# A change to a kernel

A Trainium2 kernel in Tile. Each change is traced through the code before it is run; then its result is given, and at the end why.

## The inputs

From the reference program:

~~~python
D_MODEL = 1024
BATCH = 1
SEQ = 512
DEPTH = 2
N_HEADS = 16
HEAD_DIM = D_MODEL // N_HEADS
D_FF = -(-8 * D_MODEL // (3 * 256)) * 256
N_A_LAYERS = DEPTH // 2
N_B_LAYERS = DEPTH - N_A_LAYERS
BLOCK = 128
ROPE_THETA = 10000.0
NORM_EPS = 1e-6
DILATED_BRANCHES = ((128, 1), (512, 4), (2048, 16))
N_A_LAYERS_2 = DEPTH // 2
N_B_LAYERS_2 = DEPTH - N_A_LAYERS_2
HG_HEADS = 8
HG_DIM = D_MODEL // HG_HEADS
HG_CHUNK = 32
SW_Q_HEADS = 16
SW_KV_HEADS = 4
SW_HEAD_DIM = D_MODEL // SW_Q_HEADS
SW_GROUP = SW_Q_HEADS // SW_KV_HEADS
SW_WINDOW = 128
REL_BUCKETS = 32
REL_MAX_DIST = 128
FFN_DIM = 2816
CONV_WIDTH = 3
ALPHA = (2.0 * DEPTH) ** 0.25
BETA = (8.0 * DEPTH) ** -0.25
LN_EPS = 1e-5
RMS_EPS = 1e-6
_drawn_inputs = setup_inputs
def setup_inputs(seed=0):
    out = dict(first_inputs(seed))
    for name, value in second_inputs(seed + 1).items():
        if name != "x":
            out[name + "_2"] = value
    return out
def setup_inputs(seed=0):
    import zlib
    import numpy as np
    out = dict(_drawn_inputs(seed))
    spreads = {}
    factors = {'norm_mix': 3.402,
     'norm_kv': 8.0,
     'norm_ffn': 3.038,
     'norm_final': 2.821,
     'hgrn_lb_logits_2': 4.947,
     'hgrn_gnorm_w_2': 29.438,
     'swa_sinks_2': 31.274,
     'rel_bias_2': 4.545,
     'ffn_conv_b_2': 8.0}
    for name, (base, spread) in spreads.items():
        noise = np.random.default_rng([zlib.crc32(name.encode()), seed]).standard_normal(out[name].shape)
        drawn = base * np.exp(spread * noise) if base else spread * noise
        out[name] = __import__('jax').numpy.asarray(drawn.astype(out[name].dtype))
    for name, factor in factors.items():
        out[name] = (out[name] * factor).astype(out[name].dtype)
    return out
~~~

## The kernel

This version passes the check below. Parts that the changes do not touch are left out, as marked.

~~~python
import math
from itertools import chain
import numpy as np
import concourse.bass as bass
from concourse import mybir
F32 = mybir.dt.float32
F32R = mybir.dt.float32r
I32 = mybir.dt.int32
U8 = mybir.dt.uint8
AF = mybir.ActivationFunctionType
ALU = mybir.AluOpType
PSUM = bass.MemoryType.PSUM
P = 128
S = 512
KT = 8
FT = 22
CHUNKS = ((0, 8), (8, 7), (15, 7))
ALPHA = 4.0 ** 0.25
LATE = 4
# ... lines 20 to 25 stand in the diff
def plan():
    out = []
    def cols(w, m, ks=range(KT), gain=None):
        out.append((w, [(k, m) for k in ks], gain))
    def rows(w, c, gain=None):
        for k0 in (0, 4):
            out.append((w, [(k, cc) for k in range(k0, k0 + 4) for cc in (c, c + 1)], gain))
    def late_out(w):
        for m in range(8):
            cols(w, m, range(LATE))
        for m0 in range(0, 8, LATE_M):
            out.append((w, [(k, m) for m in range(m0, m0 + LATE_M) for k in range(LATE, KT)], None))
    def gated(wa, ca, wb, cb, wd):
        for f0, nf in CHUNKS:
            for f in range(f0, f0 + nf):
                cols(wa, ca + f)
                cols(wb, cb + f)
            for m in range(8):
                cols(wd, m, range(f0, f0 + nf))
    for s in range(4):
        for c in (0, 1):
            cols("qkv", 2 * s + c)
        for c in (0, 1):
            cols("qkv", 8 + 2 * s + c)
        rows("qkv", 16 + 2 * s)
    late_out("o_a")
    gated("gate0", 0, "up0", 0, "down0")
# ... lines 53 to 59 stand in the diff
    gated("gate1", 0, "up1", 0, "down1")
    for g in range(5):
        if g:
            rows("hg_in", 14 + 2 * g)
            for c in (0, 1):
                cols("hg_in", 22 + 2 * g + c)
        if g < 4:
            for part in (0, 8):
                for c in (0, 1):
                    cols("hg_in", part + 2 * g + c)
    late_out("hg_out")
    gated("fi0", 0, "fi0", FT, "fo0")
    cols("skv", 0)
    rows("skv", 2)
    cols("skv", 1)
    for m in range(8):
        cols("swq", m)
# ... lines 77 to 134 left out
def _lay_out(x, norm_mix, w_qkv_a, w_o_a, norm_kv, w_kv, w_q_b, w_o_b, norm_ffn, w_gate, w_up, w_down,
# ... lines 136 to 138 left out
    mats = {
        "qkv": w_qkv_a[0], "o_a": w_o_a[0], "kv": w_kv, "q_b": w_q_b[0], "o_b": w_o_b[0],
# ... lines 141 to 148 left out
    for i, (name, tiles, _) in enumerate(blocks):
        m = mats[name]
        for t, (k, c) in enumerate(tiles):
            w[i, :, t * P:(t + 1) * P] = m[k * P:(k + 1) * P, c * P:(c + 1) * P]
    rows = {
# ... lines 154 to 157 left out
    for l in (0, 1):
        rows[f"ln_mix_g{l}"], rows[f"ln_mix_b{l}"] = ln_mix_g_2[l], ln_mix_b_2[l]
        rows[f"ln_ffn_g{l}"], rows[f"ln_ffn_b{l}"] = ln_ffn_g_2[l], ln_ffn_b_2[l]
        rows[f"cb{l}"] = ffn_conv_b_2[l]
        for t in range(3):
            rows[f"cw{l}{t}"] = ffn_conv_w_2[l, t]
    v = np.zeros((P, NVEC), np.float32)
    for n, (o, wd) in VOFF.items():
        v[:, o:o + wd] = rows[n].reshape(wd, P).T
    return {
        "xT": np.ascontiguousarray(x[0].T.reshape(KT, P, S).transpose(1, 0, 2)),
# ... lines 169 to 174 left out
    def next(self):
        self.i += 1
        return self.items[self.i % len(self.items)]
class Prog:
    def __init__(self, tc, A, out, stop=None):
        self.tc, self.nc, self.A, self.out, self.stop = tc, tc.nc, A, out, stop
    def defer(self, f):
        self.pend.append(f)
    def flush(self):
        pend, self.pend = self.pend, []
        for f in pend:
            f()
    def mm(self, out, l, r, start, stop=False):
        self.nc.tensor.matmul(out, lhsT=l, rhs=r, start=start, stop=True, skip_group_check=True)
    def warm(self, n):
        for _ in range(n):
            self.mm(self.bank[0][:, 0:P], self.ones, self.ones, True)
# ... lines 192 to 197 left out
    def w_dma(self, i):
        if i >= len(self.blocks):
            return
        nc, (name, tiles, gain) = self.nc, self.blocks[i]
        n = len(tiles) * P
        st = self.ring.tile([P, 1024], F32, name="wst", bufs=2)
        nc.sync.dma_start(out=st[:, 0:n], in_=self.A["w"][i, :, 0:n])
        if gain:
            k0 = tiles[0][0]
            nk = len(set(k for k, _ in tiles))
            g = self.vec(gain)[:, k0:k0 + nk]
            v = st[:, 0:n].rearrange("p (k c) -> p k c", k=nk)
            nc.gpsimd.tensor_tensor(out=v, in0=v, in1=g.unsqueeze(2).to_broadcast([P, nk, n // nk]), op=ALU.mult)
        self.staged[i] = st
    def w_room(self, pool, n):
        self.rooms.append((pool.tile([P, 1024], F32R, name=f"whi{n}", bufs=1), pool.tile([P, 1024], F32R, name=f"wlo{n}", bufs=1)))
    def w_hi(self):
# ... lines 215 to 218 left out
        while self.n_dma <= i:
# ... lines 220 to 222 left out
        self.split[i] = self.rooms.pop(0)
        self.nc.scalar.activation(out=self.split[i][0][:, 0:n], in_=self.staged[i][:, 0:n], func=AF.Copy)
    def w_lo(self, eng=None):
# ... lines 226 to 230 left out
        st, (hi, lo) = self.staged.pop(i), self.split[i]
        (eng or self.nc.vector).tensor_tensor(out=lo[:, 0:n], in0=st[:, 0:n], in1=hi[:, 0:n].bitcast(F32), op=ALU.subtract)
        while self.n_dma <= i + 2:
# ... lines 234 to 238 left out
        assert self.blocks[i][0] == name and i < self.n_lo, (i, self.blocks[i][0], name)
        return self.split[i]
    def w_free(self, n=1):
        for _ in range(n):
            self.rooms.append(self.split.pop(min(self.split)))
    def w_done(self, n, evac):
        self.w_free(n)
        for _ in range(n):
            self.w_hi()
        evac()
        for _ in range(n):
            self.w_lo()
    def mm3(self, out, lh, ll, rh, rl, start):
# ... lines 252 to 258 stand in the diff
            self.mm3(bank, hi[:, c], lo[:, c], rhs[0][:, k, :], rhs[1][:, k, :], t == 0)
# ... lines 260 to 266 stand in the diff
        for t, k in enumerate(ks):
            c = slice(t * P, (t + 1) * P)
            for (hi, lo), bank in zip(wa, banks):
                self.mm3(bank, hi[:, c], lo[:, c], rhs[0][:, k, :], rhs[1][:, k, :], t == 0)
            if mid and k == 6:
                mid()
        self.w_done(len(names), lambda: [evac(bank) for bank, evac in zip(banks, evacs)])
        yield
    def first_cols(self, names, rhs, banks, evacs, scaled=None, late=False):
        none = lambda bank: None
        yield from self.cols_n(names[:2], range(KT), rhs, banks[:2], (none, none))
        third = self.cols(names[2], range(KT), rhs, banks[2], none)
# ... lines 279 to 281 left out
        yield from third
# ... lines 283 to 285 left out
        for bank, evac in zip(banks, evacs):
            evac(bank)
        self.flush()
    def rows(self, name, lhs, banks, evac, grain=16):
        wb = [self.w_next(name), self.w_next(name)]
        for i in range(4):
            if i % 2 == 0:
                bank = banks.next()
            out = bank[:, 256 * (i % 2):256 * (i % 2) + 256]
            ts = slice(i * P, (i + 1) * P)
            for k in range(KT):
                hi, lo = wb[k // 4]
                c = slice((k % 4) * 256, (k % 4 + 1) * 256)
                xh, xl = lhs[0][:, k, ts], lhs[1][:, k, ts]
                self.mm(out, xh, hi[:, c], k == 0 and i % 2 == 0)
                self.mm(out, xl, hi[:, c], False)
                self.mm(out, xh, lo[:, c], False)
                if (k + 1) % grain == 0 and (i % 2 == 0 or k + 1 < KT):
                    yield
            if i % 2:
                ev = lambda: (evac(i - 1, bank[:, 0:256]), evac(i, bank[:, 256:512]))
                if i == 3:
                    self.w_done(2, ev)
                else:
                    ev()
                yield
    def half_unit(self, blk, rhs, bank, own=False):
        hi, lo = blk
        def f(k, cs):
            c = slice(k * P, (k + 1) * P)
# ... lines 316 to 318 left out
    def late_a(self, name, rhs, banks, evac, grain=4):
        for m in range(8):
            yield from self.cols(name, range(LATE), rhs, banks.next(), lambda b, m=m: evac(m, b), grain)
    def late_b(self, name, rhs, banks, evac, n=8 // LATE_M):
        for m0 in range(0, n * LATE_M, LATE_M):
            blk = self.w_next(name)
            for j in range(LATE_M):
                bank = banks.next()
                u = self.late_unit(blk, j, rhs, bank)
                for k in range(KT - LATE):
                    u(k, slice(0, S))
                if j == LATE_M - 1:
                    self.w_done(1, lambda: evac(m0 + j, bank))
                else:
                    evac(m0 + j, bank)
            yield
        self.flush()
    def late_ln(self, name, rhs, banks):
        def evac(m, bank):
            self.add_alpha(m, bank)
            self.ln_shift(m, banks)
        yield from self.late_a(name, rhs, banks, evac, 2 if name == "swo" else 4)
    def late_end(self, name, rhs, g, b):
        run(self.late_b(name, rhs, Ring(self.bank[0:6]), self.ln_add, 1))
        blks = [self.w_next(name) for _ in range(3)]
        units = [(LATE_M + LATE_M * i + j, KT - LATE, lambda bank, i=i, j=j: self.late_unit(blks[i], j, rhs, bank))
# ... lines 345 to 347 left out
    def late_unit(self, blk, j, rhs, bank):
        hi, lo = blk
        def f(k, cs):
            t = (KT - LATE) * j + k
            c = slice(t * P, (t + 1) * P)
            self.mm3(bank[:, 0:cs.stop - cs.start], hi[:, c], lo[:, c], rhs[0][:, LATE + k, cs], rhs[1][:, LATE + k, cs], k == 0)
        return f
    def weave(self, lin, n_lin, side, n_side, lead=0):
        done = 0
        for _ in range(lead):
            next(lin, None)
        for j in range(n_lin):
            next(lin, None)
            while done < n_side * (j + 1) // n_lin:
                next(side, None)
# ... lines 363 to 371 stand in the diff
        for h in (0, 1):
            own, oth = slice(64 * h, 64 * h + 64), slice(64 - 64 * h, 128 - 64 * h)
            nc.scalar.activation(out=t["sk"][h][own], in_=src[own], func=AF.Copy)
            self.defer(lambda h=h, own=own, oth=oth: nc.vector.tensor_tensor(
                out=t["sk"][h][oth], in0=src[own], in1=t["sk"][h][own].bitcast(F32), op=ALU.subtract))
    def pair_q(self, t, src):
        nc = self.nc
        for h in (0, 1):
            own, oth = slice(64 * h, 64 * h + 64), slice(64 - 64 * h, 128 - 64 * h)
            nc.scalar.activation(out=t["sq"][h][own], in_=src[own], func=AF.Copy)
            nc.vector.tensor_copy(out=t["sq"][h][oth], in_=src[own])
            self.defer(lambda h=h, own=own: nc.vector.tensor_tensor(
                out=t["ql"][own], in0=src[own], in1=t["sq"][h][own].bitcast(F32), op=ALU.subtract))
    def scores(self, out, t, h, lhs, ks, qs, start):
        own = slice(64 * h, 64 * h + 64)
        a = (t["sk"][h][:, ks], t["sq"][h][:, qs]), (t["sk"][h][own, ks], t["ql"][own, qs])
        for i, (k, q) in enumerate(a):
            self.mm(out, *((k, q) if lhs == "k" else (q, k)), start and i == 0)
    def split_act(self, dst, j, src, gain=None):
        nc = self.nc
        hi, lo = dst[0][:, j, :], dst[1][:, j, :]
        if gain is None:
            nc.scalar.activation(out=hi, in_=src, func=AF.Copy)
            self.defer(lambda: nc.vector.tensor_tensor(out=lo, in0=src, in1=hi.bitcast(F32), op=ALU.subtract))
        else:
            nc.scalar.activation(out=hi, in_=src, func=AF.Copy, scale=gain)
            self.defer(lambda: nc.vector.scalar_tensor_tensor(out=lo, in0=src, scalar=gain, in1=hi.bitcast(F32),
                                                              op0=ALU.mult, op1=ALU.subtract))
    def square_sum(self, m, src, eng):
# ... lines 401 to 403 left out
        else:
            sq = self.tmp.tile([P, S], F32, name="sq", bufs=3)
            nc.scalar.activation(out=sq, in_=src, func=AF.Square)
            self.defer(lambda: eng.tensor_tensor(out=self.acc, in0=self.acc, in1=sq, op=ALU.add))
    def rms_prep(self, m, gain):
        self.split_act(self.xn, m, self.x[:, m, :], self.vec(gain, m) if gain else None)
        self.square_sum(m, self.x[:, m, :], self.nc.gpsimd)
    def rsqrt(self, y, v, t):
# ... lines 412 to 414 left out
        yield
        for _ in range(3):
            ve.tensor_tensor(out=t, in0=y, in1=y, op=ALU.mult)
            yield
            ve.scalar_tensor_tensor(out=t, in0=t, scalar=-0.5, in1=v, op0=ALU.mult, op1=ALU.mult)
            yield
            ve.scalar_tensor_tensor(out=y, in0=t, scalar=1.5, in1=y, op0=ALU.add, op1=ALU.mult)
            yield
    def rms_stats(self):
        nc, bk, sm = self.nc, self.bank[7], self.small
        for i in range(4):
            self.mm(bk[:, 2 * i:2 * i + 2], self.acc[:, i * P:(i + 1) * P], self.ones[:, 0:2], i == 0)
        nc.vector.tensor_scalar(out=sm[:, 0:4], in0=bk[:, 0:8:2], scalar1=1.0 / 1024, scalar2=1e-6,
                                op0=ALU.mult, op1=ALU.add)
        run(self.rsqrt(self.r_tok, sm[:, 0:4], sm[:, 4:8]))
# ... lines 430 to 432 left out
    def rms_bcast(self):
        bk = self.bank[7]
        for i in range(4):
            self.mm(bk[:, i * P:(i + 1) * P], self.ones, self.dg[:, i, :], i == 0)
        self.nc.scalar.activation(out=self.r_bc, in_=bk, func=AF.Copy)
    def ln_shift(self, m, banks):
        nc = self.nc
        if m == 1:
            bk = banks.next()
            self.mm(bk, self.mean_w, self.x[:, 0, :], True)
            nc.scalar.activation(out=self.r_bc, in_=bk, func=AF.Copy)
        for j in {0: (), 1: (0, 1)}.get(m, (m,)):
            nc.gpsimd.tensor_tensor(out=self.x[:, j, :], in0=self.x[:, j, :], in1=self.r_bc, op=ALU.subtract)
    def ln_add(self, m, bank, cs=slice(0, S), direct=False):
        nc, x, n = self.nc, self.x[:, m, cs], cs.stop - cs.start
        nc.vector.tensor_tensor(out=x, in0=x, in1=bank[:, 0:n], op=ALU.add)
        self.flush()
        if direct:
            sq = self.tmp.tile([P, S], F32, name="sq", bufs=3)[:, 0:n]
            nc.scalar.activation(out=sq, in_=x, func=AF.Square)
            self.direct = (x, sq)
# ... lines 454 to 458 left out
        else:
            nc.gpsimd.tensor_tensor(out=acc1, in0=acc1, in1=x, op=ALU.add)
            sq = self.tmp.tile([P, S], F32, name="sq", bufs=3)[:, 0:n]
            nc.scalar.activation(out=sq, in_=x, func=AF.Square)
            self.defer(lambda: nc.vector.tensor_tensor(out=acc, in0=acc, in1=sq, op=ALU.add))
    def ln_stats(self, hf):
        nc, ve, bk = self.nc, self.nc.vector, self.bank[7]
        for i in (0, 1):
            ts, td = slice((2 * hf + i) * P, (2 * hf + i + 1) * P), slice(i * P, (i + 1) * P)
            for c, acc in ((0, self.acc1), (2, self.acc)):
                self.mm(bk[:, 4 * i + c:4 * i + c + 2], acc[:, ts], self.avg, i + c == 0)
                if self.direct:
                    self.mm(bk[:, 4 * i + c:4 * i + c + 2], self.direct[c // 2][:, td], self.avg, False)
# ... lines 472 to 475 left out
        yield
        ve.tensor_tensor(out=t, in0=m_, in1=m_, op=ALU.mult)
        yield
        ve.scalar_tensor_tensor(out=v, in0=ms, scalar=1e-5, in1=t, op0=ALU.add, op1=ALU.subtract)
        yield
        yield from self.rsqrt(r, v, t)
# ... lines 482 to 484 left out
        yield
        for i in (0, 1):
            ve.tensor_scalar(out=self.dg2[:, 2 * hf + i, :], in0=self.ident, scalar1=m_[:, i:i + 1], scalar2=None, op0=ALU.mult)
        yield
    def ln_bcast(self, hf):
        bk = self.bank[6 + hf]
        for a, d in ((0, self.dg), (256, self.dg2)):
            for i in (0, 1):
                self.mm(bk[:, a + i * P:a + (i + 1) * P], self.ones, d[:, 2 * hf + i, :], a + i == 0)
        cs = slice(256 * hf, 256 * hf + 256)
        self.nc.scalar.activation(out=self.acc[:, cs], in_=bk[:, 0:256], func=AF.Copy)
        self.nc.scalar.activation(out=self.r_bc[:, cs], in_=bk[:, 256:512], func=AF.Copy)
    def ln_apply(self, hf):
        nc, (g, b, split) = self.nc, self.ln_args
        cs = slice(256 * hf, 256 * hf + 256)
        ts = {}
        def scale(m):
# ... lines 502 to 532 left out
        ring = Ring(self.bank[0:6])
# ... lines 534 to 560 left out
    def bridge(self, units, third, done, fill=()):
# ... lines 562 to 567 left out
        st = self.ln_stats(1)
# ... lines 569 to 580 left out
        for ks, us in ((range(1, 4), units[:2]), (range(4), units[2:]), (range(4, KT), units)):
            for k in ks:
# ... lines 583 to 593 left out
        run(rest)
        for k in range(KT):
# ... lines 596 to 600 left out
        for evac in done:
            self.w_hi()
            self.w_lo()
            evac()
    def ln_tail(self):
        rest, st = self.ln_rest, self.ln_stats(1)
        self.warm(6)
        for _ in range(3):
            next(rest)
        next(st)
        self.warm(14)
        for j, _ in enumerate(st):
# ... lines 613 to 615 left out
        run(rest)
        run(self.ln_apply(1))
    def add_res(self, m, bank):
        self.nc.vector.tensor_tensor(out=self.x[:, m, :], in0=self.x[:, m, :], in1=bank, op=ALU.add)
        self.flush()
    def add_alpha(self, m, bank):
        self.nc.vector.scalar_tensor_tensor(out=self.x[:, m, :], in0=self.x[:, m, :], scalar=ALPHA, in1=bank,
                                            op0=ALU.mult, op1=ALU.add)
        self.flush()
    def setup(self):
# ... lines 626 to 633 left out
        self.bank = [self.ps.tile([P, S], F32, name=f"bank{i}") for i in range(8)]
        self.vecs = f.tile([P, NVEC], F32, name="vecs")
        self.ident = f.tile([P, P], F32, name="ident")
        self.x = f.tile([P, KT, S], F32, name="x")
        self.xn = (f.tile([P, KT, S], F32R, name="xh"), f.tile([P, KT, S], F32R, name="xl"))
        nc.scalar.dma_start(out=self.vecs, in_=A["vecs"])
        nc.scalar.preload_act_table_set("natural_log_exp_and_others")
        for k in range(KT):
# ... lines 642 to 686 left out
    def rel_rows(self, heads):
        nc = self.nc
        for h in heads:
            bk = self.bank[3 + h % 2]
            self.mm(bk[:, 0:384], self.rel[:, h:h + 1].to_broadcast([33, P]), self.hot, True)
            r = self.tmp.tile([P, S], F32, name="sq", bufs=3)[:, 0:384]
            nc.scalar.activation(out=r, in_=bk[:, 0:384], func=AF.Copy)
            nc.sync.dma_start(out=self.A["rel_scratch"][h], in_=r)
    def stick(self):
        nc = self.nc
        lin, zr = Ring(self.bank[0:2] + self.bank[7:]), Ring(self.bank[2:6])
        with self.tc.tile_pool(name="stick", bufs=1) as pool:
            o = (pool.tile([P, KT, S], F32R, name="oh"), pool.tile([P, KT, S], F32R, name="ol"))
            identr, ntri = pool.tile([P, P], F32R, name="identr"), pool.tile([P, P], F32R, name="ntri")
            nones, causal = pool.tile([P, P], F32R, name="nones"), pool.tile([P, P], F32R, name="causal")
            consts = []
            for t, n in ((ntri, "ntri"), (causal, "causal")):
                e = pool.tile([P, S], F32, name="e", bufs=2)
                self.load_const(e[:, 0:P], n)
                consts.append((t, e[:, 0:P]))
            qk, vs = {}, {}
            def ev_q(s, c):
# ... lines 709 to 715 stand in the diff
                def f(bank):
                    t = self.tmp.tile([P, S], F32, name="sq", bufs=3)
                    nc.vector.tensor_tensor(out=t, in0=bank, in1=self.r_bc, op=ALU.mult)
                    self.pair_k(qk[2 * s + c], t)
                return f
            def ev_v(s):
                def f(i, bank):
                    nc.scalar.activation(out=vs[s][:, i, :], in_=bank, func=AF.Copy,
                                         scale=self.r_tok[:, i:i + 1])
                return f
            def group(s):
                vs[s] = pool.tile([P, 4, 256], F32, name="v", bufs=2)
                ev = [ev_q(s, 0), ev_q(s, 1), ev_k(s, 0), ev_k(s, 1)]
                if s == 0:
                    yield from self.first_cols(("qkv",) * 3, self.xn, self.bank[2:5], ev[:3], late=True)
                    nc.vector.tensor_copy(out=identr, in_=self.ident)
                    nc.vector.tensor_scalar(out=nones, in0=self.ones, scalar1=-1.0, scalar2=None, op0=ALU.mult)
# ... lines 733 to 740 stand in the diff
            UOFF, UW = (0, 384, 768), (384, 384, 512)
            JOFF = {2: 0, 3: 256, 1: 384, 0: 768}
            units = [(p, u) for p in range(8) for u in range(3)]
            st = {}
            def s1(p, u):
                if u == 0:
                    st[p] = [(pool.tile([P, 1280], F32R, name=f"sph{h}"), pool.tile([P, 1280], F32R, name=f"spl{h}"),
                              pool.tile([P, 1280], F32, name=f"w{h}")) for h in (0, 1)]
                banks = [zr.next(), zr.next()]
                st[p, u] = banks
                for n, (j, o0) in enumerate(UN[u]):
                    for h in (0, 1):
                        self.scores(banks[h][:, o0:o0 + S - P * j], qk[p], h, "k", slice(P * j, P * j + P), slice(P * j, S), n == 0)
                for n, (j, o0) in enumerate(UN[u]):
                    for h in (0, 1):
                        self.mm(banks[h][:, o0:o0 + P], identr, causal, False)
                W, off = UW[u], UOFF[u]
                es = st[p, u, "e"] = []
                for h in (0, 1):
                    e = pool.tile([P, S], F32, name="e", bufs=2)
                    nc.scalar.activation(out=e[:, 0:W], in_=banks[h][:, 0:W], func=AF.Abs)
                    nc.scalar.activation(out=e[:, 0:W], in_=e[:, 0:W], func=AF.Exp, scale=-1.0)
                    nc.scalar.activation(out=e[:, 0:W], in_=e[:, 0:W], func=AF.Ln, bias=1.0)
                    es.append(e)
            def s1b(p, u):
                W, off, banks = UW[u], UOFF[u], st[p, u]
                for h, e in enumerate(st.pop((p, u, "e"))):
                    sp = pool.tile([P, S], F32, name="sp", bufs=2)
                    nc.vector.scalar_tensor_tensor(out=sp[:, 0:W], in0=banks[h][:, 0:W], scalar=0.0, in1=e[:, 0:W],
                                                   op0=ALU.max, op1=ALU.add)
                    hi, lo, _ = st[p][h]
                    nc.vector.tensor_copy(out=hi[:, off:off + W], in_=sp[:, 0:W])
                    nc.vector.tensor_tensor(out=lo[:, off:off + W], in0=sp[:, 0:W], in1=hi[:, off:off + W].bitcast(F32),
                                            op=ALU.subtract)
            def s2(p, u):
                banks = st.pop((p, u))
                W, off = UW[u], UOFF[u]
                for h in (0, 1):
                    for j, o0 in UN[u]:
                        for part in (0, 1):
                            sp = st[p][h][part]
                            n = S - P * j
                            self.mm(banks[h][:, o0:o0 + n], ntri, sp[:, JOFF[j]:JOFF[j] + n], False)
                            for jj in range(j + 1, 4):
                                n = S - P * jj
                                b0 = o0 + P * (jj - j)
                                self.mm(banks[h][:, b0:b0 + n], nones, sp[:, JOFF[jj]:JOFF[jj] + n], False)
                for h in (0, 1):
                    nc.scalar.activation(out=st[p][h][2][:, off:off + W], in_=banks[h][:, 0:W], func=AF.Exp)
            def s3(p):
                v = vs[p // 2]
                ob = self.bank[6]
                for n, j in enumerate((0, 1, 2, 3)):
                    for h in (0, 1):
                        hv = (2 * (p % 2) + h) * 64
                        self.mm(ob[64 * h:64 * h + 64, P * j:S], v[:, j, hv:hv + 64],
                                st[p][h][2][:, JOFF[j]:JOFF[j] + S - P * j], n == 0)
                nc.scalar.activation(out=o[0][:, p, :], in_=ob, func=AF.Copy)
                nc.vector.tensor_tensor(out=o[1][:, p, :], in0=ob, in1=o[0][:, p, :].bitcast(F32), op=ALU.subtract)
# ... lines 800 to 807 left out
            def steps(a, b):
                for t in range(a, b):
                    step(t)
                    yield
            run(group(0))
            for s in range(1, 4):
                self.weave(chain(values(s - 1), group(s)), 12, steps(6 * s - 6, 6 * s), 6)
            self.weave(chain(values(3), self.late_a("o_a", o, lin, self.add_res)), 4 + LATE_N, steps(18, 26), 8)
            def fin(m, bank):
                self.add_res(m, bank)
                self.rms_prep(m, "norm_ffn0")
            run(self.late_b("o_a", o, Ring(self.bank[0:6]), fin))
    def swiglu(self, l, gain_next):
        nc = self.nc
        lin = Ring(self.bank[0:6])
        with self.tc.tile_pool(name="ffn", bufs=1) as pool:
            h = (pool.tile([P, 8, S], F32R, name="hh"), pool.tile([P, 8, S], F32R, name="hl"))
            hold = {}
            def ev_g(bank):
# ... lines 827 to 830 left out
                self.flush()
# ... lines 832 to 838 left out
            for ci, (f0, nf) in enumerate(CHUNKS):
                evs = [e for i in range(nf) for e in ((f"gate{l}", ev_g), (f"up{l}", ev_u(i)))]
                if ci == 0:
                    run(self.first_cols([n for n, _ in evs[:3]], self.xn, [lin.next() for _ in range(3)],
                                        [e for _, e in evs[:3]]))
                    evs = evs[3:]
                for n, e in evs:
                    run(self.cols(n, range(KT), self.xn, lin.next(), e))
                def ev(m):
                    def f(bank):
                        self.add_res(m, bank)
# ... lines 850 to 852 left out
                self.flush()
                d = f"down{l}"
                run(self.cols_n((d, d), range(nf), h, (lin.next(), lin.next()), (ev(0), ev(1))))
                for m in range(2, 8):
                    run(self.cols(d, range(nf), h, lin.next(), ev(m)))
                self.flush()
    def dilated(self):
        nc = self.nc
        lin, zr, tr = Ring(self.bank[0:2] + self.bank[7:]), Ring(self.bank[2:4]), Ring(self.bank[4:6])
        nc.scalar.preload_act_table_set("natural_log_exp_and_others")
        with self.tc.tile_pool(name="dil", bufs=1) as pool:
            o = (pool.tile([P, KT, S], F32R, name="oh"), pool.tile([P, KT, S], F32R, name="ol"))
            cosr = pool.tile([P, S], F32, name="cosr")
            sinr = pool.tile([P, S], F32, name="sinr")
# ... lines 867 to 916 stand in the diff
                    nc.vector.tensor_tensor_reduce(out=pr[h][:, 0:W], in0=banks[h][:, 0:W],
                                                   in1=lnc[:, 384 - P * i:S], scale=1.0, scalar=NEG,
                                                   op0=ALU.add, op1=ALU.max, accum_out=sm[:, h:h + 1])
                nc.vector.tensor_scalar(out=sm[:, 2:4], in0=sm[:, 0:2], scalar1=-1.0, scalar2=None, op0=ALU.mult)
                for h in (0, 1):
                    nc.scalar.activation(out=pr[h][:, 0:W], in_=pr[h][:, 0:W], func=AF.Exp, bias=sm[:, 2 + h:3 + h],
                                         accum_out=sm[:, 4 + h:5 + h])
                st[p, i] = (pr, sm, W)
            def dn(p, i):
                pr, sm, W = st[p, i]
                nc.vector.reciprocal(out=sm[:, 4:6], in_=sm[:, 4:6])
                for h in (0, 1):
                    nc.vector.tensor_scalar(out=pr[h][:, 0:W], in0=pr[h][:, 0:W], scalar1=sm[:, 4 + h:5 + h], scalar2=None,
                                            op0=ALU.mult)
            def d2(p, i):
                pr, _, _ = st.pop((p, i))
                for h in (0, 1):
# ... lines 934 to 948 stand in the diff
                        self.mm(ob[64 * h:64 * h + 64, P * j:S], v[:, j, hv:hv + 64],
                                st[p][h][:, WOFF[j]:WOFF[j] + S - P * j], j == 0)
                nc.scalar.activation(out=o[0][:, p, :], in_=ob, func=AF.Copy)
                nc.vector.tensor_tensor(out=o[1][:, p, :], in0=ob, in1=o[0][:, p, :].bitcast(F32), op=ALU.subtract)
            def steps(a, b):
                for t in range(a, b):
                    if LAG <= t < len(units) + LAG:
                        d2(*units[t - LAG])
                    if t < len(units):
                        d1(*units[t])
                    if 1 <= t <= len(units):
                        dn(*units[t - 1])
# ... lines 961 to 970 stand in the diff
            run(self.late_b("o_b", o, Ring(self.bank[0:6]), fin))
    def hgrn(self):
        nc = self.nc
        lin = Ring(self.bank[0:3])
        with self.tc.tile_pool(name="hgrn", bufs=1) as pool:
            o = (pool.tile([P, KT, S], F32R, name="oh"), pool.tile([P, KT, S], F32R, name="ol"))
            eye = pool.tile([P, P], U8, name="eye")
            lvl = pool.tile([P, 7, 64], U8, name="lvl")
            nc.vector.tensor_copy(out=eye, in_=self.ident)
            t = pool.tile([P, S], F32, name="a", bufs=2)
            self.load_const(t[:, 0:448], "lvl")
            nc.vector.tensor_copy(out=lvl.rearrange("p a b -> p (a b)"), in_=t[:, 0:448])
# ... lines 983 to 985 left out
            def ev_q(g, c):
                def f(bank):
                    self.flush()
# ... lines 989 to 994 left out
            def ev_f(g, c):
                hh = 2 * g + c
                def f(bank):
                    self.flush()
# ... lines 999 to 1009 left out
            def ev_v(g):
                def f(i, bank):
                    nc.scalar.activation(out=hd[g]["v"][:, i, :], in_=bank, func=AF.Copy,
                                         scale=self.r_tok[:, i:i + 1])
                return f
            def ev_g(g, c):
                def f(bank):
                    self.flush()
# ... lines 1018 to 1024 left out
            def group(g):
                hd[g] = {n: pool.tile([P, 2, S], F32, name="h" + n, bufs=2) for n in "qk"}
                hd[g]["t"] = pool.tile([P, 2, S], F32, name="ht", bufs=2)
                ev = [ev_q(g, 0), ev_q(g, 1), ev_f(g, 0), ev_f(g, 1)]
                if g == 0:
                    yield from self.first_cols(("hg_in",) * 3, self.xn, self.bank[2:5], ev[:3])
                    for m in range(KT):
                        nc.vector.scalar_tensor_tensor(out=self.x[:, m, :], in0=self.x[:, m, :],
                                                       scalar=self.vec("norm_final", m), in1=self.r_bc,
                                                       op0=ALU.mult, op1=ALU.mult)
                for e in ev[3 if g == 0 else 0:]:
                    yield from self.cols("hg_in", range(KT), self.xn, lin.next(), e)
            def rest(g):
                hd[g]["v"] = pool.tile([P, 4, 256], F32, name="hv", bufs=1)
                hd[g]["g"] = pool.tile([P, 2, S], F32, name="hg", bufs=1)
                yield from self.rows("hg_in", self.xn, lin, ev_v(g))
                for c in (0, 1):
                    yield from self.cols("hg_in", range(KT), self.xn, lin.next(), ev_g(g, c))
            def scan(g):
                self.flush()
# ... lines 1045 to 1050 left out
                for h in (0, 1):
                    bk = ring.next()
                    for i in range(4):
                        ts = slice(P * i, P * i + P)
                        self.mm(bk[:, ts], k[:, h, ts], q[:, h, ts], i == 0)
                    bks.append(bk)
# ... lines 1057 to 1060 left out
                yield
# ... lines 1062 to 1064 left out
                for l in range(9):
                    w = 1 << l
                    bk = ring.next()
                    self.flush()
                    if l < 7:
                        for h in (0, 1):
                            for i in range(4):
                                c0 = 256 * h + 64 * i
                                r = q[:, h, P * i:P * i + P].rearrange("p (b two w) -> p b two w", two=2, w=w)[:, :, 1, :]
                                self.mm(bk[:, c0:c0 + 64].rearrange("p (b w) -> p b w", w=w), k[:, h, P * i:P * i + P], r,
                                        h + i == 0)
                    elif l == 7:
                        for h in (0, 1):
                            for i in (0, 1):
                                c0 = 256 * h + P * i
                                self.mm(bk[:, c0:c0 + P], k[:, h, 256 * i:256 * i + P], q[:, h, 256 * i + P:256 * i + 256],
                                        h + i == 0)
                    else:
                        for h in (0, 1):
                            bk = ring.next()
                            for i in (0, 1):
                                self.mm(bk[:, 256 * i:256 * i + 256], k[:, h, P * i:P * i + P], q[:, h, 256:S], i == 0)
                            nc.scalar.activation(out=so2[:, h].rearrange("p b c -> p (b c)"), in_=bk, func=AF.Copy)
                    if l < 8:
                        qv = qf.rearrange("p (n two w) -> p n two w", two=2, w=w)
                        kv = kf.rearrange("p (n two w) -> p n two w", two=2, w=w)
                        tv = T.rearrange("p (n two) -> p n two", two=2)
                        n = 512 // w
                        nc.gpsimd.tensor_tensor(out=kv[:, :, 0, :], in0=kv[:, :, 0, :],
# ... lines 1094 to 1107 left out
                ob = [self.bank[6], self.bank[7]]
# ... lines 1109 to 1119 left out
                for h in (0, 1):
                    sq = self.tmp.tile([P, S], F32, name="sq", bufs=3)
# ... lines 1122 to 1148 left out
    def conv_ffn(self, l, last, fill=()):
        nc = self.nc
        lin = Ring(self.bank[0:6])
        with self.tc.tile_pool(name="cffn", bufs=1) as pool:
# ... lines 1153 to 1174 left out
            for ci, (f0, nf) in enumerate(CHUNKS):
                evs = [e for i in range(nf) for e in (ev_a(f0 + i), ev_b(f0 + i, i))]
                if ci == 0:
                    banks = [lin.next() for _ in range(3)]
# ... lines 1179 to 1184 left out
                def ev(m):
# ... lines 1186 to 1206 left out
    def window(self):
        nc = self.nc
        lin, zr, tr = Ring(self.bank[0:2]), Ring(self.bank[2:4] + [self.bank[5], self.bank[7]]), self.bank[4]
        with self.tc.tile_pool(name="win", bufs=1) as pool:
# ... lines 1211 to 1222 left out
            qs, st = {}, {}
# ... lines 1224 to 1230 left out
            def ev_v(i, bank):
                nc.scalar.activation(out=v[:, i, :], in_=bank, func=AF.Copy)
# ... lines 1233 to 1237 left out
            def d1(p, i):
                q, kv = qs[p], p // 2
                j0 = max(i - 1, 0)
                W = (i - j0 + 1) * P
                if i == 0:
                    st[p] = pool.tile([P, 2, 4, 256], F32, name="wT", bufs=2)
                banks = (zr.next(), zr.next())
                for h in (0, 1):
                    hs = slice(64 * h, 64 * h + 64)
# ... lines 1247 to 1249 left out
                for h in (0, 1):
                    sk = sink[:, 2 * p + h:2 * p + h + 1]
# ... lines 1252 to 1260 left out
            def dn(p, i):
                pr, sm, W = st[p, i]
# ... lines 1263 to 1266 left out
            def d2(p, i):
                pr, _, _ = st.pop((p, i))
                j0 = max(i - 1, 0)
                W = P * (i + 1 - j0)
# ... lines 1271 to 1273 left out
                dst = st[p].rearrange("p h j c -> p h (j c)")[:, :, 256 * i + P - W:256 * i + P]
# ... lines 1275 to 1279 left out
            def d3(p):
                ob, kv = self.bank[6], p // 2
# ... lines 1282 to 1289 left out
            def steps(a, b):
                for t in range(a, b):
                    if WLAG <= t < len(units) + WLAG:
                        d2(*units[t - WLAG])
                    if t < len(units):
                        d1(*units[t])
                    if 1 <= t <= len(units):
                        dn(*units[t - 1])
                    if t > WLAG and units[t - WLAG - 1][1] == 3:
                        d3(units[t - WLAG - 1][0])
                    yield
# ... lines 1301 to 1333 left out
                tc.tile_pool(name="tmp", bufs=2) as self.tmp, tc.tile_pool(name="ps", bufs=1, space=PSUM) as self.ps:
# ... lines 1335 to 1367 left out
def run(g):
    for _ in g:
        pass
# ... lines 1371 to 1385 left out
~~~

## The check

Each version is built for the chip and then run in the instruction-level simulator with its race detector on. The run must end, and the outputs must be finite and agree with the reference within bounds. A version can fail by a data race, a semaphore race, a deadlock, NaN or inf, wrong values, a read of memory that it has not written, or a refusal by the build. The simulator fills memory that was never written with NaN and refuses most reads of bytes that still belong to an earlier tile. Tile gives a tile its slot at its first write; tiles of one tag take their slots in the order in which the code first writes them, while other ready work may be reordered; a deadlock over slots is found when the kernel is built. The race detector takes semaphore waits and drains, with what follows from them, as order. Queue order serves between TensorE's matmuls and transposes, except in the row-tile case below; on another engine it does not order a compute instruction's write after an earlier compute instruction's read, whatever the distance. It also counts as data races, when nothing orders them, two engines on one PSUM bank and 32-partition quadrant, reads included; two matmuls from different row tiles of one tiling mode into one bank and quadrant; and two Pool instructions in which different Q7 cores both read or both write the same 16 partitions, the cores being counted from each operand's start partition. A wait on an engine's compute instruction covers its earlier compute instructions. Most reads of SBUF or PSUM bytes last written under another tensor's name are refused, padding included.

## Change 1, to the kernel above

~~~diff
--- before.py
+++ after.py
@@ -20,6 +20,9 @@
 LATE_M = 2
 LAG = 2
 WLAG = 3
+DUE = 3
+LEAD = 3
+RG = 4
 LATE_N = 8 * (1 + (LATE > 4))
 NEG = -1.0e30
 BIG = -(2.0 ** 100)
@@ -53,7 +56,6 @@
     for s in range(4):
         for c in (0, 1):
             cols("kv", 2 * s + c, gain="norm_kv")
-        for c in (0, 1):
             cols("q_b", 2 * s + c, gain="norm_mix1")
         rows("kv", 8 + 2 * s, gain="norm_kv")
     late_out("o_b")
@@ -252,7 +254,7 @@
         self.mm(out, lh, rh, start)
         self.mm(out, ll, rh, False)
         self.mm(out, lh, rl, False)
-    def cols(self, name, ks, rhs, bank, evac, grain=4):
+    def cols(self, name, ks, rhs, bank, evac, grain=4, then=None):
         hi, lo = self.w_next(name)
         for t, k in enumerate(ks):
             c = slice(t * P, (t + 1) * P)
@@ -260,7 +262,8 @@
             if (t + 1) % grain == 0 and t + 1 < len(ks):
                 yield
         self.w_done(1, lambda: evac(bank))
-        self.flush()
+        if then:
+            then()
         yield
     def cols_n(self, names, ks, rhs, banks, evacs, mid=None):
         wa = [self.w_next(n) for n in names]
@@ -363,9 +366,9 @@
                 done += 1
         run(lin)
         run(side)
-    def pair_tiles(self, pool, bufs):
-        t = {n: [pool.tile([P, S], F32R, name=f"{n}{h}", bufs=bufs) for h in (0, 1)] for n in ("sk", "sq")}
-        t["ql"] = pool.tile([P, S], F32R, name="ql", bufs=bufs)
+    def pair_tiles(self, make):
+        t = {n: [make(f"{n}{h}") for h in (0, 1)] for n in ("sk", "sq")}
+        t["ql"] = make("ql")
         return t
     def pair_k(self, t, src):
         nc = self.nc
@@ -709,7 +712,7 @@
                 def f(bank):
                     t = self.tmp.tile([P, S], F32, name="sq", bufs=3)
                     nc.vector.scalar_tensor_tensor(out=t, in0=bank, scalar=0.125, in1=self.r_bc, op0=ALU.mult, op1=ALU.mult)
-                    qk[2 * s + c] = self.pair_tiles(pool, 3)
+                    qk[2 * s + c] = self.pair_tiles(lambda n: pool.tile([P, S], F32R, name=n, bufs=3))
                     self.pair_q(qk[2 * s + c], t)
                 return f
             def ev_k(s, c):
@@ -733,8 +736,7 @@
                     for t, e in consts:
                         nc.vector.tensor_copy(out=t, in_=e)
                 for e in ev[3 if s == 0 else 0:]:
-                    yield from self.cols("qkv", range(KT), self.xn, lin.next(), e)
-                    self.flush()
+                    yield from self.cols("qkv", range(KT), self.xn, lin.next(), e, then=self.flush)
             def values(s):
                 yield from self.rows("qkv", self.xn, lin, ev_v(s), 8)
             UN = (((2, 0), (3, 256)), ((1, 0),), ((0, 0),))
@@ -867,50 +869,64 @@
             lnc = pool.tile([P, S], F32, name="lnc")
             for t, n in ((cosr, "cos"), (sinr, "sin"), (lnc, "lncount")):
                 self.load_const(t, n)
-            qkv, st = {}, {}
+            qk, vs, st, due = {}, {}, {}, []
             def scaled():
                 nc.vector.tensor_tensor(out=cosr, in0=cosr, in1=self.r_bc, op=ALU.mult)
                 nc.vector.tensor_tensor(out=sinr, in0=sinr, in1=self.r_bc, op=ALU.mult)
-            def ev_rope(dst, c, scale):
+            def tiles(p):
+                if p % 3 < 2:
+                    return self.pair_tiles(lambda n: pool.tile([P, S], F32R, name=n, bufs=2))
+                room = iter([o[i][:, m, :] for m in (7, 6, 5) for i in (0, 1)])
+                return self.pair_tiles(lambda n: next(room))
+            def tick(n=1):
+                self.flush()
+                for e in due:
+                    e[0] -= n
+                while due and due[0][0] <= 0:
+                    due.pop(0)[1]()
+            def ev_rope(p, part):
                 def f(bank):
-                    d = dst[:, c, :]
+                    scale = 0.125 if part else 1.0
+                    if not part:
+                        qk[p] = tiles(p)
                     t2 = pool.tile([P, S], F32, name="t2", bufs=2)
                     t3 = pool.tile([P, S], F32, name="t3", bufs=2)
+                    d = self.tmp.tile([P, S], F32, name="sq", bufs=3)
                     nc.vector.scalar_tensor_tensor(out=t2, in0=bank, scalar=scale, in1=sinr, op0=ALU.mult, op1=ALU.mult)
                     for a in range(0, P, 32):
                         nc.sync.dma_start(out=t3[a:a + 32, :], in_=t2[a ^ 32:(a ^ 32) + 32, :])
                     nc.vector.scalar_tensor_tensor(out=d, in0=bank, scalar=scale, in1=cosr, op0=ALU.mult, op1=ALU.mult)
                     nc.gpsimd.tensor_tensor(out=d, in0=d, in1=t3, op=ALU.add)
+                    due.append([DUE, lambda: (self.pair_q if part else self.pair_k)(qk[p], d)])
                 return f
             def ev_v(s):
                 def f(i, bank):
-                    nc.scalar.activation(out=qkv[s][2][:, i, :], in_=bank, func=AF.Copy,
+                    nc.scalar.activation(out=vs[s][:, i, :], in_=bank, func=AF.Copy,
                                          scale=self.r_tok[:, i:i + 1])
                 return f
             def group(s):
-                q = pool.tile([P, 2, S], F32, name="q", bufs=2)
-                k = pool.tile([P, 2, S], F32, name="k", bufs=2)
-                qkv[s] = (q, k, pool.tile([P, 4, 256], F32, name="v", bufs=2))
-                ev = [("kv", ev_rope(k, 0, 1.0)), ("kv", ev_rope(k, 1, 1.0)), ("q_b", ev_rope(q, 0, 0.125)),
-                      ("q_b", ev_rope(q, 1, 0.125))]
+                ev = [(n, ev_rope(2 * s + c, part)) for c in (0, 1) for part, n in enumerate(("kv", "q_b"))]
                 if s == 0:
                     yield from self.first_cols([n for n, _ in ev[:3]], self.xn, self.bank[2:5], [e for _, e in ev[:3]],
                                                scaled)
                 for n, e in ev[3 if s == 0 else 0:]:
                     yield from self.cols(n, range(KT), self.xn, lin.next(), e, 2)
             def values(s):
-                yield from self.rows("kv", self.xn, lin, ev_v(s))
+                vs[s] = pool.tile([P, 4, 256], F32, name="v", bufs=2)
+                yield from self.rows("kv", self.xn, lin, ev_v(s), RG)
+            def ticked(pieces):
+                for _ in pieces:
+                    tick()
+                    yield
             WOFF = (0, 512, 1024, 1536)
             units = [(p, i) for p in range(8) for i in range(4)]
             def d1(p, i):
-                q, k, _ = qkv[p // 2]
-                c, W = p % 2, P * (i + 1)
+                W = P * (i + 1)
                 if i == 0:
-                    st[p] = [pool.tile([P, 1920], F32, name=f"wT{h}", bufs=2) for h in (0, 1)]
+                    st[p] = [pool.tile([P, 1664], F32, name=f"wT{h}", bufs=2) for h in (0, 1)]
                 banks = (zr.next(), zr.next())
                 for h in (0, 1):
-                    hs = slice(64 * h, 64 * h + 64)
-                    self.mm(banks[h][:, 0:W], q[hs, c, P * i:P * i + P], k[hs, c, 0:W], True)
+                    self.scores(banks[h][:, 0:W], qk[p], h, "q", slice(0, W), slice(P * i, P * i + P), True)
                 sm = pool.tile([P, 6], F32, name="sm", bufs=3)
                 pr = [pool.tile([P, S], F32, name=f"pr{h}", bufs=LAG + 1) for h in (0, 1)]
                 for h in (0, 1):
@@ -934,15 +950,15 @@
                     bk = tr.next()
                     for j in range(i + 1):
                         nc.tensor.transpose(bk[:, P * j:P * j + P], pr[h][:, P * j:P * j + P], self.ident)
-                    dst = st[p][h].rearrange("p (j c) -> p j c", j=5)[:, 0:i + 1, P * i:P * i + P] if i < 3 else \
-                        st[p][h][:, P * i:P * i + 384 * 4].rearrange("p (j c) -> p j c", j=4)[:, :, 0:P]
+                    at = 256 if i == 3 else 0
+                    dst = st[p][h][:, P * i - at:P * i - at + 384 * (i + 1)].rearrange("p (j c) -> p j c", c=384)[:, :, at:at + P]
                     src = bk[:, 0:P * i + P].rearrange("p (j c) -> p j c", c=P)
                     if h:
                         nc.vector.tensor_copy(out=dst, in_=src)
                     else:
                         nc.scalar.activation(out=dst, in_=src, func=AF.Copy)
             def d3(p):
-                v, ob = qkv[p // 2][2], self.bank[6]
+                v, ob = vs[p // 2], self.bank[6]
                 for j in range(4):
                     for h in (0, 1):
                         hv = (2 * (p % 2) + h) * 64
@@ -961,10 +977,12 @@
                     if t > LAG and units[t - LAG - 1][1] == 3:
                         d3(units[t - LAG - 1][0])
                     yield
-            run(group(0))
+            run(ticked(group(0)))
+            tick(DUE)
             for s in range(1, 4):
-                self.weave(chain(values(s - 1), group(s)), 18 - 2 * (s == 1), steps(8 * s - 8, 8 * s), 8, 2 * (s == 1))
-            self.weave(chain(values(3), self.late_a("o_b", o, lin, self.add_res)), 2 + LATE_N, steps(24, 33 + LAG), 9 + LAG)
+                self.weave(ticked(chain(values(s - 1), group(s))), 24 - LEAD * (s == 1), steps(8 * s - 8, 8 * s), 8, LEAD * (s == 1))
+            tick(DUE)
+            self.weave(chain(values(3), self.late_a("o_b", o, lin, self.add_res)), 8 + LATE_N, steps(24, 33 + LAG), 9 + LAG)
             def fin(m, bank):
                 self.add_res(m, bank)
                 self.rms_prep(m, "norm_ffn1")
~~~

### Trace

1. The hunks in order.
 - Constants: DUE = 3, LEAD = 3, RG = 4.
 - `plan()`: kv and q_b blocks now alternate per c.
 - `cols`: the unconditional `self.flush()` becomes an optional `then`.
 - `pair_tiles`: takes a maker.
 - stick: the same tiles through a lambda; `then=self.flush` replaces two flushes.
 - dilated: q and k become split F32R tiles sk0, sk1, sq0, sq1, ql (2 slots, or slices of `o`), a `due` list with `tick`, d in tmp tag "sq" (3 slots), and v tiles made in `values`.
 - d1: uses `scores` into `zr` banks 2 and 3; wT shrinks to 1664 columns.
 - d2: new addressing. d3: reads `vs`.
 - Weaves: new counts, with `ticked` around all but the last one.

2. Plan order. `ev = [... for c in (0, 1) for part, n in enumerate(("kv", "q_b"))]` gives kv, q_b, kv, q_b for each s, the same as the plan. The name assert holds, and `first_cols` takes kv, q_b, kv.

3. Space in dil per partition. Before: q 8 KiB, k 8 KiB, wT 4 x 7680 = 30720 bytes, in all 47104. After: five tags x 2 x 2048 = 20480, wT 4 x 6656 = 26624, in all 47104. There is no growth.

4. wT addressing. d3 reads block (j, i) at 512j + 128(i - j) = 384j + 128i. d2 at i = 0 writes 0:128. At i = 2 the start is 256 and the length 1152, giving 256 + 384j. At i = 3, at = 256, the start is 128 and the length 1536, ending at 1664; the block lies at 128 + 384j + 256 = 384j + 384. All agree, and d3's last read is 1536:1664.

5. Scores. With "q", lhsT is sq[h][:, 128 columns] and rhs is sk[h][:, 0:W]: hi·hi from the own half and lo·hi from the other. The second matmul adds sk[own] against ql[own] with start False. The quadrants of the bank were cleared by the first matmul. h = 0 and h = 1 use separate banks, so their 64-row tiles do not share a bank. The operands are F32R on both sides.

6. Pieces. `rows` at grain 4: i = 0 gives 2, i = 1 gives 1 plus the last yield, then the same again, so 8. Each `cols` at grain 2 gives 4. 8 + 16 = 24, which matches `24 - LEAD * (s == 1)` with lead 3.

7. Borrowed slices of `o`: do p = 2 and p = 5 collide? p = 2 is read at t = 8 to 11, the last at piece 12 of weave s = 2. p = 5's k is evacuated at piece 20 and paired at piece 22. p = 5 is read up to t = 23; d3(5), the first writer of o[..,5], runs at t = 26, because units[23] = (5,3). `late_a` reads only k below 4. No collision.

8. Pool slots: p = 3 reuses p = 0, 4 reuses 1, 6 reuses 3, 7 reuses 4. p = 7's k is paired at piece 22 of s = 3, and p = 4's last read is t = 19 at piece 12. Each old tile's reads are written before the new tile's first write.

9. Tag "sq" with three slots. `first_cols` makes d0, d1, d2. The next `cols` ticks three times, and the third tick runs the three pair calls; their deferred subtractions wait for the next tick. The fourth d is written inside piece 4, before that tick in code order. Is this a deadlock? The deferred subtractions need only d, and the hi half already written by ScalarE, and their outputs already have slots. They are ready work and may move ahead of the blocked write. It closes.

10. Who writes ql before its first read? `pair_q` writes sq at once but defers ql: `self.defer(lambda ...: nc.vector.tensor_tensor(out=t["ql"][own], ...))`. That runs only at a later `flush`. `tick` calls `self.flush()` first and runs due entries after, so a pair call made by a tick leaves its ql pending until the next flush.
 - After group(0): `tick(DUE)` runs pair_q(1), leaving ql pending. The s = 1 weave is ticked, and its first lead piece flushes. p = 1 is read at t = 4. Good.
 - Middle: p = 3's q is evacuated at piece 24 of s = 1, paired at piece 2 of s = 2 and flushed at piece 3. It is read at t = 12. Good.
 - Last: p = 7's q is evacuated at piece 24 of s = 3, leaving a count of 2. `tick(DUE)` flushes what was pending, then runs pair_q(7), whose two ql subtractions stay pending. The next weave is `chain(values(3), self.late_a(...))` with no `ticked`.

11. Which flush comes first in the last weave? n_lin = 8 + 8 = 16 and n_side = 11. Side counts 11(j+1)//16 for pieces 1 to 9: 0, 1, 2, 2, 3, 4, 4, 5, 6. So t = 24, 25, 26 and 27 run after pieces 2, 3, 5 and 6, and t = 28 runs after piece 8. Unit 28 is (7, 0). Pieces 1 to 8 are all `values(3)`: `rows` has no flush, and `ev_v` is only a ScalarE copy. The first `add_res`, which does flush, is in piece 9. d1, dn, d2, d3 and `steps` have none. `w_done` calls `w_hi` and `w_lo`, whose printed lines have no flush; a few of their lines are left out.

12. So d1(7, 0) issues `scores` with `t["ql"][own, qs]` of p = 7 before any instruction that writes that tile. sk and sq of p = 7 are written: pair_k ran at piece 22 and flushed at 23, and sq was written at once. ql is not. Dependencies are drawn in the order of the code, so the later subtractions cannot serve as the producer of this read. The slots of tag ql hold data of earlier pairs (p = 4 and 6), and p = 7's ql has no writer yet. The read is of bytes never written under that name.

13. Could the old tile's bytes merely give wrong numbers? The check refuses most reads of bytes last written under another tensor's name, and this matmul's read of `ql` among them, so the refusal comes before any comparison.

14. Removal of the flush in `cols` elsewhere. In stick it is restored by `then`. `late_a` flushes through `add_res` and `add_alpha`. swiglu's `ev_g` flushes, and an explicit flush precedes the down projection. hgrn's evacuations and `scan` flush. The window and conv_ffn lines are partly left out, so nothing is claimed there.

15. Weighing. Space, slot order, borrowed slices and wT indices close. One fault stands on every schedule: the ql tile of pair 7 is read at t = 28 while its writers are still in the deferred list. The forecast is a refused read of an unwritten tile, unless an unseen line of `w_hi` or `w_lo` flushes.

Verdict before the run: it reads memory that it has not written, or goes out of bounds (chance of passing: 10 in 100).

### Result

The version deadlocked.

~~~text
DeadlockException: Deadlock detected!
Tile sq_4964 (needed by I-4970, InstTensorScalarPtr from kernel.py::898) is waiting for a slot of tag 'sq' (without tag= or offset=, a tile's tag is its name) of pool 'tmp' (bufs=3); all of that tag's slots are held by sq_4896, sq_4906, sq_4921.
Tile wst_4973 (needed by I-4974, InstDMACopy from kernel.py::206) is waiting for a slot of tag 'wst' (without tag= or offset=, a tile's tag is its name) of pool 'ring' (bufs=2); all of that tag's slots are held by wst_4831, wst_4879.
If the tiles on a line above must be live at the same time, raise bufs= for their tag or give some of them another tag.
  line 1397, in kernel: with tile.TileContext(nc) as tc:
~~~

## Trying a fix

Step 9 saw these events but took them to close. In group(0), `first_cols` ends with three rope evacuations and no yield: `sq_4896`, `sq_4906` and `sq_4921` hold all three `sq` slots. The next `cols` ticks at k = 1, 3 and 5; the third tick makes the pair calls and defers their subtractions. Its last piece writes the fourth `d`, `sq_4964`, in I-4970 before the tick that flushes them. The old tiles' last readers thus stand behind the blocked Vector write. The second line agrees: `w_lo`, behind I-4970 on Vector, likely did not pass it, so `wst_4831` stays held and I-4974 waits. `due.append([DUE, ...])` set it off. A repair needs one more tick before that evacuation: a yield after `first_cols`, without more space. The deferred `ql` of steps 10 to 12 needs a flush too.

~~~diff
--- before.py
+++ after.py
@@ -910,4 +910,5 @@
                     yield from self.first_cols([n for n, _ in ev[:3]], self.xn, self.bank[2:5], [e for _, e in ev[:3]],
                                                scaled)
+                    yield
                 for n, e in ev[3 if s == 0 else 0:]:
                     yield from self.cols(n, range(KT), self.xn, lin.next(), e, 2)
@@ -983,4 +984,5 @@
                 self.weave(ticked(chain(values(s - 1), group(s))), 24 - LEAD * (s == 1), steps(8 * s - 8, 8 * s), 8, LEAD * (s == 1))
             tick(DUE)
+            self.flush()
             self.weave(chain(values(3), self.late_a("o_b", o, lin, self.add_res)), 8 + LATE_N, steps(24, 33 + LAG), 9 + LAG)
             def fin(m, bank):
~~~

With the extra tick the three pair calls come after piece 2 of the next `cols` and their subtractions after piece 3, before piece 4 writes the fourth `d`. Later evacuations lie four pieces apart and drain in three. `run(ticked(group(0)))` counts no pieces, so no weave count or space total moves. The added flush writes pair 7's `ql` before t = 28. The risk left is the flush removed from `cols`, whose left-out callers in `window` or `conv_ffn` may rely on it. Chance of passing: 77 in 100.

The patched version passed the check.

The run confirms that with both hunks the build completes and the check passes; the patched version was not run on a chip. The patch cures the fault and keeps `DUE` and the deferred list. It gives up one piece of distance before the first pair calls. The added `self.flush()` was not tried alone, so its need rests on steps 10 to 12, and on the left-out lines of `w_hi` and `w_lo` holding no flush.

## Why change 1 failed

A slot is released only after all accessors of its tile. Inside `tc.manual_schedule()`, where each engine issues its instructions in the order written, a reader that the code emits after the blocked write on the same engine cannot run first. Before the change the rope results went into the `q` and `k` tiles, so no deferred reader of a rope result held a slot of `sq`.

The second fault, in `ql`, follows another rule: a read takes its producer from what the code has written so far, so deferred writes have to be flushed before it.

On a chip. The build stops while the instructions are being ordered, so no program exists and nothing reaches a chip.

The trace in hindsight. The forecast was wrong, and step 9 is where it went wrong. It placed the fourth `d` correctly "inside piece 4, before that tick", then closed on "They are ready work and may move ahead of the blocked write". That reordering was assumed: this kernel is built inside `tc.manual_schedule()`, and there a reader emitted after a blocked write on VectorE cannot go first. The words "their outputs already have slots" are false for `ql`, whose first write is the deferred subtraction itself; a slot of that tag was free, so this did not cause the stop. Step 15 carries the error on where it says that slot order closes.

Steps 10 to 12 name a second fault, and their counts hold. No run shows its effect in the failing version, whose build stopped first. The patched version does not have it: `self.flush()` after the last `tick(DUE)` emits those writes before `scores`. The other recounted numbers, such as 47104 bytes and 24 pieces, stand.

To carry over. When a change delays readers of a pooled tile through a deferred list, count the tiles of that tag first written before the list is flushed. If one more than `bufs` is written while every held tile still has an unemitted reader, do not count on reordering to free a slot.
